# A change to a kernel

A Trainium2 kernel in raw Bass. Each change is traced through the code before it is run; then its result is given, and at the end why.

## The inputs

From the reference program:

~~~python
D_MODEL = 1024
BATCH = 1
SEQ = 256
DEPTH = 2
A_HEAD_DIM = 64
A_Q_HEADS = 8
A_KV_HEADS = 2
WINDOW = 128
ROPE_THETA = 10000.0
B_HEADS = 4
B_HEAD_DIM = 128
B_CONV = 4
B_CHUNK = 64
LRU_WIDTH = D_MODEL
LRU_BLOCKS = 4
LRU_CONV = 4
LRU_C = 8.0
D_FF = 4 * D_MODEL
A_Q_W = A_Q_HEADS * A_HEAD_DIM
A_KV_W = A_KV_HEADS * A_HEAD_DIM
B_W = B_HEADS * B_HEAD_DIM
HYB_SPLITS = (A_Q_W, A_KV_W, A_KV_W, 3 * B_W, B_W, B_HEADS, B_HEADS)
HYB_PROJ = A_Q_W + 2 * A_KV_W + 4 * B_W + 2 * B_HEADS
MIX_W = A_Q_W + B_W
N_HYB = (DEPTH + 1) // 2
N_REC = DEPTH // 2
DN_ALPHA = (2 * DEPTH) ** 0.25
DN_BETA = (8 * DEPTH) ** -0.25
LN_EPS = 1e-5
NORM_EPS = 1e-6
GRID_W = 64
CTX_LEN = 256
D_FF_2 = 4 * D_MODEL
N_MOD = 6
MLA_HEADS = 8
QK_NOPE = 64
QK_ROPE = 32
QK_DIM = QK_NOPE + QK_ROPE
V_DIM = 64
MLA_WIDTH = MLA_HEADS * V_DIM
Q_LORA = 256
KV_LORA = 128
AXIS_DIM = QK_ROPE // 2
Q_BLOCK = 128
SM_SCALE = 1.0 / math.sqrt(QK_DIM)
CONF_WIDTH = 256
CONF_K = 31
SC_WIDTH = 256
SC_K = 3
def setup_inputs(seed=0):
    out = dict(first_inputs(seed))
    for name, value in second_inputs(seed + 1).items():
        if name != "x":
            out[name + "_2"] = value
    return out
def setup_inputs(seed=0):
    import zlib
    import numpy as np
    out = dict(_drawn_inputs(seed))
    spreads = {}
    factors = {'hyb_sinks': 8.0,
     'hyb_a_log': 3.805,
     'hyb_norm_w': 8.0,
     'rec_conv_b': 3.165,
     'rec_b_a': 8.0,
     'rec_b_x': 8.0,
     'g_post_mix_2': 2.843,
     'g_post_mlp_2': 2.924,
     'g_q_2': 8.0,
     'g_kv_2': 3.548,
     'conf_dw_b_2': 7.486,
     'conf_ln_g_2': 4.164,
     'conf_ln_b_2': 8.0,
     'g_branch_2': 2.721}
    for name, (base, spread) in spreads.items():
        noise = np.random.default_rng([zlib.crc32(name.encode()), seed]).standard_normal(out[name].shape)
        drawn = base * np.exp(spread * noise) if base else spread * noise
        out[name] = __import__('jax').numpy.asarray(drawn.astype(out[name].dtype))
    for name, factor in factors.items():
        out[name] = (out[name] * factor).astype(out[name].dtype)
    return out
~~~

## The kernel

This version passes the check below. Parts that the changes do not touch are left out, as marked.

~~~python
import math
import numpy as np
import concourse.bass as bass
from concourse import mybir
F32 = mybir.dt.float32
F32R = mybir.dt.float32r
ALU = mybir.AluOpType
ACT = mybir.ActivationFunctionType
AX = mybir.AxisListType
P = 128
D = 1024
KT = D // P
SEQ = 256
CTX = 256
TB = SEQ + CTX
D_FF = 4096
DEPTH = 2
QUARTERS = D_FF // D
# ... lines 19 to 21 left out
A_DH = 64
# ... lines 23 to 28 left out
QK = 96
NOPE = 64
DV = 64
SM_SCALE = 1.0 / math.sqrt(QK)
# ... lines 33 to 36 left out
SPLIT_SLOTS = 4
LEAD = SPLIT_SLOTS - 1
FIRST = 2
BANKS = 4
# ... lines 41 to 62 left out
MOD_INDEX = {u: m for m, u in enumerate(u for r in MOD_RANGE.values() for u in r)}
# ... lines 64 to 82 left out
def _columns(widths):
    at, out = 0, {}
    for name, width in widths:
        out[name] = at
        at += width
    return out, at
SCOL, N_SHARED = _columns(_SHARED)
HCOL, N_HYB = _columns(_HYB)
def program(nc, xT_in, ctxT_in, weights, params_in, shared_in, hyb_in, out):
    psum = nc.alloc_psum_tensor("psum", [P, 8, 512], F32)
    MODBANK = 7
    raw_ring = nc.alloc_sbuf_tensor("raw_ring", [P, RAW_SLOTS, D], F32)
    hi_ring = nc.alloc_sbuf_tensor("hi_ring", [P, SPLIT_SLOTS, D], F32R)
    lo_ring = nc.alloc_sbuf_tensor("lo_ring", [P, SPLIT_SLOTS, D], F32R)
    x = nc.alloc_sbuf_tensor("x", [P, KT, TB], F32)
    X_AT = (nc.sbuf_base + 31) // 32 * 32
    x_hi = nc.alloc_sbuf_tensor("x_hi", [P, KT, TB], F32R)
    x_lo = nc.alloc_sbuf_tensor("x_lo", [P, KT, TB], F32R)
    par = nc.alloc_sbuf_tensor("par", [P, N_PARAMS], F32)
    shared = nc.alloc_sbuf_tensor("shared", [P, N_SHARED], F32)
    ones = nc.alloc_sbuf_tensor("ones", [P, P], F32)
    eps = nc.alloc_sbuf_tensor("eps", [P, 2], F32)
    stat = nc.alloc_sbuf_tensor("stat", [P, TB], F32)
# ... lines 106 to 113 left out
    nc.alloc_sbuf_tensor("lam_place", [P, 6, KT], F32)
    SOFT_AT = (nc.sbuf_base + 31) // 32 * 32
    nc.alloc_sbuf_tensor("soft_place", [P, 4, 32], F32)
# ... lines 117 to 119 left out
    END = nc.sbuf_usable_end
    class Region:
        def __init__(self, start, end):
            self.at, self.end = start, end
        def __call__(self, name, shape, dtype=F32):
            n = 4 * int(np.prod(shape[1:]))
            t = nc.alloc_sbuf_tensor_at(name, shape, dtype, offset=self.at)
            self.at += (n + 31) // 32 * 32
            assert self.at <= self.end, (name, self.at, self.end)
# ... lines 129 to 139 left out
    h_pad_at = r.at
    h_pad = r("h_pad", [P, 12, SEQ + B_TAPS - 1])
    h_pad_end = r.at
# ... lines 143 to 151 left out
    h_late = r.at
    h_vb = r("h_vb", [P, PAIRS, P])
    h_kbe_at = r.at
# ... lines 155 to 189 left out
    def bank(b, n=512):
        return psum[:, b, 0:n]
# ... lines 192 to 200 left out
    consts_set, split_hi, x_ready = sem("consts_set"), sem("split_hi"), sem("x_ready")
    pe_step, act_step, dve_step = sem("pe_step"), sem("act_step"), sem("dve_step")
    flags = {}
    def flag(name):
        if name not in flags:
            flags[name] = sem(name)
        return flags[name]
# ... lines 208 to 220 left out
        now["exp"] = False
    HYB_TILES = 12
    def lo_split(dve, u, n=None):
        n = u if n is None else n
        dve.wait_ge(hi_ready, n + 1)
        nc.vector.tensor_tensor(lo_ring[:, u % SPLIT_SLOTS, :], raw_ring[:, u % RAW_SLOTS, :],
                                hi_ring[:, u % SPLIT_SLOTS, :].bitcast(F32), ALU.subtract).then_inc(lo_ready, 1)
    def next_lo(dve, u):
        if u + LEAD < UNITS:
            lo_split(dve, u + LEAD)
    def unit(pe, u, hi, lo, T, first=None, n=None, turn=None):
        n = u if n is None else n
        turn = u // BANKS if turn is None else turn
        pe.wait_ge(lo_ready, n + 1)
        if u >= BANKS:
            pe.wait_ge(drained[u % BANKS], turn)
        s = u % SPLIT_SLOTS
        for k in range(KT):
            if first:
                first(k)
            w_hi, w_lo = hi_ring[:, s, k * P:(k + 1) * P], lo_ring[:, s, k * P:(k + 1) * P]
            nc.tensor.matmul(bank(u % BANKS, T), w_hi, hi[:, k, 0:T], start=(k == 0), stop=False)
# ... lines 243 to 262 stand in the diff
    def wait_drained(engine, u, turn=None):
        engine.wait_ge(drained[u % BANKS], (u // BANKS if turn is None else turn) + 1)
    def turn_group(pe, g):
        pe.wait_ge(flag("rows_read"), g + 1)
        if g:
            pe.wait_ge(flag("group_copied"), g)
        for j in range(2):
            c = 256 + 8 * (g % 4) + 4 * j
            last = nc.tensor.transpose(psum[:, MODBANK, c:c + 4], mod_rows[0:4, j * P:(j + 1) * P], ident[0:4, 0:4])
        last.then_inc(flag("group_turned"), 1)
    def mods(pe, place):
        for u in MOD_RANGE[place]:
            g, half = divmod(MOD_INDEX[u], 2)
            pe.wait_ge(lo_ready, u + 1)
            pe.wait_ge(drained[u % BANKS], u // BANKS)
            if half == 0 and g:
                pe.wait_ge(flag("rows_read"), g)
                if g >= 2:
                    pe.wait_ge(flag("group_copied"), g - 1)
            for k in range(4):
                q = 4 * half + k
                w_hi, w_lo = (ring[:, u % SPLIT_SLOTS, 2 * k * P:2 * (k + 1) * P] for ring in (hi_ring, lo_ring))
                nc.tensor.matmul(psum[0:4, MODBANK, 0:2 * P], cond[:, q, 0:4], w_hi, start=(q == 0), stop=False)
                last = nc.tensor.matmul(psum[0:2, MODBANK, 0:2 * P], cond[:, q, 0:2], w_lo, start=False,
# ... lines 287 to 319 left out
    def hyb_pe(pe):
# ... lines 321 to 327 left out
        for u in range(HYB_IN):
            unit(pe, u, x_hi, x_lo, SEQ, first=(lambda k: pe.wait_ge(x_ready, k + 1)) if u == 0 else None)
# ... lines 330 to 339 left out
            if u in (12, 16):
# ... lines 341 to 343 left out
                for i in range(4):
                    last = nc.tensor.matmul(cells(5, 4, SEQ)[:, i, :], ones[:, :], h_sq[:, i, :], start=True, stop=True)
# ... lines 346 to 388 left out
        for level in range(1, len(DN_BLOCKS)):
            for part, half in enumerate(HALVES):
# ... lines 391 to 396 left out
            for part, half in enumerate(HALVES):
# ... lines 398 to 403 left out
            for part, half in enumerate(HALVES):
# ... lines 405 to 438 left out
        for h in range(B_HEADS):
            last = nc.tensor.matmul(cells(0, B_HEADS, SEQ)[:, h, :], ones[:, :], h_sq[:, h, :], start=True, stop=True)
# ... lines 441 to 472 left out
        for u in range(U_HOUT, U_HOUT + KT):
            unit(pe, u, x_hi, x_lo, SEQ, first=(lambda k: pe.wait_ge(flag("merged"), 2)) if u == U_HOUT else None)
    def hyb_act(act, link):
# ... lines 476 to 480 left out
        nc.scalar.activation(cond[:, :, 0:2], silu_c[:, :, :], ACT.Copy).then_inc(flag("cond_hi"), 1)
        act.wait_ge(x_loaded, 16)
        for k in range(KT):
            nc.scalar.activation(x_hi[:, k, 0:SEQ], x[:, k, 0:SEQ], ACT.Copy).then_inc(split_hi, 1)
# ... lines 485 to 495 left out
        def conv_rstd(n):
# ... lines 497 to 500 left out
            link(nc.scalar.activation(h_rs[:, :, :].rearrange("p a b -> p (a b)"), psum[:, 5:7, :].rearrange("p a b -> p (a b)"),
                                      ACT.Ln, bias=eps[:, 1:2]))
            exp_set()
            nc.scalar.activation(h_rs[:, :, :], h_rs[:, :, :], ACT.Exp, scale=-0.5).then_inc(flag("banks56_read"), 1)
        pending = []
        for u in range(HYB_IN):
            wait_unit(act, u)
            if u < HYB_TILES:
                nc.scalar.activation(h_pad[:, u, B_TAPS - 1:], bank(u % BANKS, SEQ), ACT.Copy).then_inc(drained[u % BANKS], 1)
                if 1 <= u <= 4:
                    silu(u - 1)
            elif u < 17:
                nc.scalar.activation(h_qk[:, u - 12, :], bank(u % BANKS, SEQ), ACT.Copy).then_inc(drained[u % BANKS], 1)
            elif u == 17:
                nc.scalar.activation(h_vT[:, :], bank(u % BANKS, SEQ), ACT.Copy).then_inc(drained[u % BANKS], 1)
# ... lines 516 to 518 left out
            if u == 1:
# ... lines 520 to 523 left out
                nc.scalar.activation(row2(BETA), h_lg[:, :, 0:4], ACT.Exp, scale=-1.0).then_inc(flag("exp_abs"), 1)
# ... lines 525 to 528 left out
            if u == 11:
                act.wait_ge(flag("decay_in"), 1)
                exp_set()
                nc.scalar.activation(h_decay[:, :, :], h_decay[:, :, :], ACT.Exp, scale=-1.0).then_inc(flag("exp_g"), 1)
# ... lines 533 to 546 left out
        nc.scalar.activation(h_v[:, :, :], cells(0, 2, P), ACT.Copy).then_inc(flag("v_rows_read"), 1)
        act.wait_ge(flag("AT_ps"), 1)
        nc.scalar.activation(h_AT[:, :, :], cells(5, PAIRS, P), ACT.Copy).then_inc(flag("AT_ready"), 1)
        act.wait_ge(flag("qkT_ps"), 1)
        nc.scalar.activation(h_qkT[:, :, :], cells(3, PAIRS, P), ACT.Copy).then_inc(flag("qkT_ready"), 1)
        for level in range(1, len(DN_BLOCKS)):
            for dst, b, done, ready in ((h_Q, 0, "MT_ps", "MT_ready"), (h_TT, 5, "TT_ps", "TT_ready")):
                for part, half in enumerate(HALVES):
                    act.wait_ge(flag(done), 2 * level + part - 1)
                    nc.scalar.activation(dst[:, half[0]:half[-1] + 1, :], cells(b + part, PAIRS // 2, P), ACT.Copy).then_inc(flag(ready), 1)
        act.wait_ge(flag("u_ps"), 1)
        nc.scalar.activation(h_u[:, :, :], cells(0, PAIRS, P), ACT.Copy).then_inc(flag("u_ready"), 1)
        act.wait_ge(flag("S_ps"), 1)
        nc.scalar.activation(h_S[:, :, :], cells(3, 4, P), ACT.Copy).then_inc(flag("S_ready"), 1)
# ... lines 561 to 564 left out
        link(nc.scalar.activation(h_rs[:, :, :], cells(0, 4, SEQ), ACT.Ln, bias=eps[:, 1:2], scale=1.0 / P))
        exp_set()
        nc.scalar.activation(h_rs[:, :, :], h_rs[:, :, :], ACT.Exp, scale=-0.5).then_inc(flag("o_rstd"), 1)
        for f in range(2):
            act.wait_ge(flag("a_max"), f + 1)
            for i in range(8):
# ... lines 571 to 573 left out
                nc.scalar.activation(part, part, ACT.Exp, bias=h_soft[:, 1, i:i + 1],
# ... lines 575 to 578 left out
            nc.scalar.activation(h_pT[:, :, :].rearrange("p t c -> p (t c)").rearrange("p (j c) -> p j c", c=P), cells(2, 12, P),
                                 ACT.Copy).then_inc(flag("a_pT_ready"), 1)
        act.wait_ge(flag("o_gated"), 1)
        nc.scalar.activation(x_hi[:, 4:8, 0:SEQ], h_o, ACT.Copy).then_inc(flag("merged_hi"), 1)
        act.wait_ge(flag("a_out_ps"), 2)
        nc.scalar.activation(x_hi[:, 0:4, 0:SEQ], cells(5, 4, SEQ), ACT.Copy).then_inc(flag("merged_hi"), 1)
    def hyb_dve(dve, link):
        link(nc.vector.memset(ones[:, :], 1.0))
        link(nc.vector.memset(eps[:, 0:1], LN_EPS))
        nc.vector.memset(eps[:, 1:2], EPS).then_inc(consts_set, 1)
# ... lines 589 to 591 left out
        for k in range(KT):
            dve.wait_ge(split_hi, k + 1)
            nc.vector.tensor_tensor(x_lo[:, k, 0:SEQ], x[:, k, 0:SEQ], x_hi[:, k, 0:SEQ].bitcast(F32), ALU.subtract).then_inc(x_ready, 1)
# ... lines 595 to 598 left out
        nc.vector.tensor_tensor(cond[:, :, 2:4], silu_c[:, :, :], cond[:, :, 0:2].bitcast(F32), ALU.subtract).then_inc(flag("cond_split"), 1)
# ... lines 600 to 627 left out
        for u in range(HYB_IN):
# ... lines 629 to 635 left out
            if u == 6:
                dve.wait_ge(flag("cumsum"), 1)
                link(nc.vector.tensor_copy(row(G), psum[:, 4, 16:24]))
                for p in range(PAIRS):
                    last = nc.vector.tensor_scalar(h_gb[:, p, :], ones[:, :], row(G, p, p + 1), None, ALU.mult)
                last.then_inc(flag("gb_ready"), 1)
            if u == 10:
                dve.wait_ge(flag("g_rows"), 1)
                rows = cells(5, PAIRS, P)
                for p in range(PAIRS):
                    nc.vector.tensor_scalar(h_decay[:, p, :], rows[:, p, :], row(G, p, p + 1), 0.0, ALU.subtract, ALU.max)
                nc.vector.tensor_tensor(row(TAIL, 0, 4), rows[:, 0:4, P - 1], row(G, 0, 4), ALU.subtract).then_inc(flag("decay_in"), 1)
# ... lines 648 to 682 left out
        link(nc.vector.tensor_tensor(h_T[:, :, :], bc(ident, PAIRS), h_T[:, :, :], ALU.subtract))
        dve.wait_ge(flag("AT_ready"), 1)
        link(nc.vector.tensor_tensor(h_TT[:, :, :], h_AT[:, :, :], bc(hc("up"), PAIRS), ALU.mult))
        nc.vector.tensor_tensor(h_TT[:, :, :], bc(ident, PAIRS), h_TT[:, :, :], ALU.subtract).then_inc(flag("T_ready"), 1)
# ... lines 687 to 692 left out
        for level in range(1, len(DN_BLOCKS)):
# ... lines 694 to 698 left out
            for part, half in enumerate(HALVES):
                dve.wait_ge(flag("TMT_ps"), 2 * level + part - 1)
                c = slice(half[0], half[-1] + 1)
                nc.vector.tensor_tensor(h_T[:, c, :], h_T[:, c, :], cells(2 + part, PAIRS // 2, P), ALU.subtract).then_inc(flag("T_ready"), 1)
# ... lines 703 to 709 left out
        nc.vector.tensor_tensor(h_vn[:, :, :], h_u[:, B_HEADS:, :], cells(4, 4, P), ALU.subtract).then_inc(flag("vn_ready"), 1)
# ... lines 711 to 718 left out
        for f in range(2):
# ... lines 720 to 728 left out
            nc.vector.tensor_tensor(two(3), bc(sinks, 2), two(0), ALU.subtract)
# ... lines 730 to 734 left out
            for b, part in enumerate((h_p[:, :, 0:P], h_p[:, :, P:3 * P])):
# ... lines 736 to 740 left out
        nc.vector.tensor_tensor(x_lo[:, 4:8, 0:SEQ], h_o, x_hi[:, 4:8, 0:SEQ].bitcast(F32), ALU.subtract).then_inc(flag("merged"), 1)
        dve.wait_ge(flag("merged_hi"), 2)
        nc.vector.tensor_tensor(x_lo[:, 0:4, 0:SEQ], cells(5, 4, SEQ), x_hi[:, 0:4, 0:SEQ].bitcast(F32),
                                ALU.subtract).then_inc(flag("merged"), 1)
# ... lines 745 to 760 left out
    def norm_pe(pe, n, T, mean=None):
        if mean:
            for k in range(KT):
                wait_drained(pe, mean[1] + k)
                last = nc.tensor.matmul(bank(4, T), ones[:, :], y[:, k, 0:T], start=(k == 0), stop=(k == KT - 1))
            last.then_inc(flag("mean_ps"), 1)
            mods(pe, f"mean{mean[0]}")
        for k in range(KT):
            pe.wait_ge(flag("norm_sq"), KT * n + k + 1)
            last = nc.tensor.matmul(bank(5, T), ones[:, :], sq[:, k, 0:T], start=(k == 0), stop=(k == KT - 1))
# ... lines 771 to 775 left out
    def norm_rstd_act(act, link, n, T, e):
        act.wait_ge(flag("norm_sum"), n + 1)
        exp_set()
        link(nc.scalar.activation(stat[:, 0:T], bank(5, T), ACT.Ln, bias=eps[:, e:e + 1], scale=1.0 / D))
        exp_set()
        nc.scalar.activation(rstd[:, 0:T], stat[:, 0:T], ACT.Exp, scale=-0.5).then_inc(flag("norm_rstd"), 1)
    def squares_act(act, n, T, src, name, at):
        for k in range(KT):
            act.wait_ge(flag(name), at + k + 1)
            nc.scalar.activation(sq[:, k, 0:T], src[:, k, 0:T], ACT.Square).then_inc(flag("norm_sq"), 1)
    def split_act(act, s, T, src):
        for k in range(KT):
            act.wait_ge(flag("normed_f32"), KT * s + k + 1)
            nc.scalar.activation(x_hi[:, k, 0:T], src[:, k, 0:T], ACT.Copy).then_inc(split_hi, 1)
    def split_dve(dve, s, k, T, src):
        dve.wait_ge(split_hi, KT * (s + 1) + k + 1)
        nc.vector.tensor_tensor(x_lo[:, k, 0:T], src[:, k, 0:T], x_hi[:, k, 0:T].bitcast(F32), ALU.subtract).then_inc(x_ready, 1)
    LN_AFTER = (1, 3, 5, 7)
    def layer_norm_dve(dve, link, n, ln, g, b, s):
        T = SEQ
# ... lines 796 to 800 left out
        for k in range(KT):
# ... lines 802 to 806 left out
            else:
                last.then_inc(flag("normed_f32"), 1)
                if k:
                    split_dve(dve, s, k - 1, T, x)
                if k in LN_AFTER:
                    pass_mod(dve, MOD_RANGE[f"norm{ln}"][LN_AFTER.index(k)])
        if s is not None:
            split_dve(dve, s, KT - 1, T, x)
# ... lines 815 to 818 left out
    def modulated_dve(dve, link, n, T, l, part, s):
        dve.wait_ge(flag("norm_rstd"), n + 1)
        for k in range(KT):
# ... lines 822 to 825 left out
            last.then_inc(flag("normed_f32"), 1)
            if k:
                split_dve(dve, s, k - 1, T, y)
        split_dve(dve, s, KT - 1, T, y)
# ... lines 830 to 837 left out
    def mlp_pe(pe, m, base, T, s):
        with pe.Fori(0, QUARTERS) as i:
            turn = lambda u: i * 4 + u // BANKS
            first_units(pe, base, x_hi, x_lo, T, lambda k: pe.wait_ge(x_ready, KT * (s + 1) + k + 1), i * 16 + base, turn)
            for u in range(base + FIRST, base + KT):
                unit(pe, u, x_hi, x_lo, T, n=i * 16 + u, turn=turn(u))
            for j in range(KT):
                u = base + KT + j
                unit(pe, u, hid_hi, hid_lo, T,
                     first=(lambda k: pe.wait_ge(flag("hidden_ready"), i * KT + (KT * QUARTERS * m + k + 1))) if j == 0 else None,
                     n=i * 16 + u, turn=turn(u))
    def mlp_act(act, m, base, T):
        with act.Fori(0, QUARTERS) as i:
            for j in range(KT):
                u = base + j
                turn = i * 4 + u // BANKS
# ... lines 854 to 857 left out
                wait_drained(act, u, turn)
                nc.scalar.activation(hid_hi[:, j, 0:T], relu[:, j % 2, 0:T], ACT.Square).then_inc(flag("hidden_hi"), 1)
    def mlp_dve(dve, m, base, T):
        with dve.Fori(0, QUARTERS) as i:
            for j in range(KT):
# ... lines 863 to 866 left out
                nc.vector.tensor_tensor(hid_lo[:, j, 0:T], relu2[:, j % 2, 0:T], hid_hi[:, j, 0:T].bitcast(F32),
                                        ALU.subtract).then_inc(flag("hidden_ready"), 1)
# ... lines 869 to 886 left out
    def rec_pe(pe, s):
        first_units(pe, U_REC, x_hi, x_lo, SEQ, lambda k: pe.wait_ge(x_ready, KT * (s + 1) + k + 1))
        for u in range(U_REC + FIRST, U_REC + KT):
            unit(pe, u, x_hi, x_lo, SEQ)
        for b in range(GATES):
# ... lines 892 to 897 left out
            for g, dst in enumerate((bank(u % BANKS), bank(4 + b % 2))):
                for m in range(2):
                    o = dst[:, m * SEQ:(m + 1) * SEQ]
                    for k in range(2):
                        c = (g * 4 + m * 2 + k) * P
                        w_hi, w_lo = hi_ring[:, u % SPLIT_SLOTS, c:c + P], lo_ring[:, u % SPLIT_SLOTS, c:c + P]
                        nc.tensor.matmul(o, w_hi, r_hi[:, 2 * b + k, :], start=(k == 0), stop=False)
                        nc.tensor.matmul(o, w_hi, r_lo[:, 2 * b + k, :], start=False, stop=False)
                        last = nc.tensor.matmul(o, w_lo, r_hi[:, 2 * b + k, :], start=False, stop=(k == 1))
            last.then_inc(unit_done, 1)
        mods(pe, "gates")
        for u in range(U_RGELU, U_RGELU + KT):
            unit(pe, u, x_hi, x_lo, SEQ)
        mods(pe, "scan")
        first_units(pe, U_ROUT, x_hi, x_lo, SEQ, lambda k: pe.wait_ge(x_ready, KT * (s + 2) + k + 1))
        for u in range(U_ROUT + FIRST, U_ROUT + KT):
            unit(pe, u, x_hi, x_lo, SEQ)
    def rec_act(act, link, s):
# ... lines 916 to 919 left out
        for k in range(KT + 1):
            if k < KT:
                u = U_REC + k
                wait_unit(act, u)
                nc.scalar.activation(r_pad[:, k, B_TAPS - 1:], bank(u % BANKS, SEQ), ACT.Copy).then_inc(drained[u % BANKS], 1)
            if k:
                act.wait_ge(flag("r_conv"), k)
                nc.scalar.activation(r_hi[:, k - 1, :], r_x[:, k - 1, :], ACT.Copy).then_inc(flag("r_hi_ready"), 1)
        for b in range(GATES):
            u = U_GATES + b
            wait_unit(act, u)
            for m in range(2):
                k = 2 * b + m
                other_set()
                last = nc.scalar.activation(r_t[:, k, :], bank(u % BANKS)[:, m * SEQ:(m + 1) * SEQ], ACT.Sigmoid, bias=pcol("b_a", k))
            last.then_inc(drained[u % BANKS], 1)
            for m in range(2):
                k = 2 * b + m
                other_set()
                last = nc.scalar.activation(r_i[:, k, :], bank(4 + b % 2)[:, m * SEQ:(m + 1) * SEQ], ACT.Sigmoid, bias=pcol("b_x", k))
# ... lines 940 to 942 left out
            for k in (2 * b, 2 * b + 1):
                other_set()
                nc.scalar.activation(r_s[:, k, :], r_t[:, k, :], ACT.Tanh, scale=r_lam[:, 5, k:k + 1]).then_inc(flag("r_tanh"), 1)
        act.wait_ge(flag("r_tanh"), KT)
        for k in range(KT):
            exp_set()
            nc.scalar.activation(r_t[:, k, :], r_t[:, k, :], ACT.Exp, scale=r_lam[:, 4, k:k + 1]).then_inc(flag("r_decay"), 1)
        for h in range(2):
            c = slice(4 * h, 4 * h + 4)
            other_set()
            nc.scalar.activation(r_s[:, c, :], r_s[:, c, :], ACT.Sqrt, scale=-1.0).then_inc(flag("r_sqrt"), 1)
# ... lines 954 to 959 left out
    def rec_dve(dve, link, s):
# ... lines 961 to 970 left out
        def lo(k):
            dve.wait_ge(flag("r_hi_ready"), k + 1)
            nc.vector.tensor_tensor(r_lo[:, k, :], r_x[:, k, :], r_hi[:, k, :].bitcast(F32), ALU.subtract).then_inc(flag("r_ready"), 1)
        for k in range(KT):
# ... lines 975 to 983 left out
            if k:
                lo(k - 1)
            next_lo(dve, u)
        lo(KT - 1)
# ... lines 988 to 1005 left out
        for k in range(KT):
            wait_drained(dve, U_RGELU + k)
            nc.vector.tensor_tensor(r_q[:, k, :], r_q[:, k, :], r_gate[:, k, :], ALU.mult).then_inc(flag("normed_f32"), 1)
        for k in range(KT):
            if k == 0:
                wait_unit(dve, U_RGELU + KT - 1)
            split_dve(dve, s + 1, k, SEQ, r_q)
# ... lines 1013 to 1023 left out
    c_u_at = r.at
# ... lines 1025 to 1027 left out
    c_b = r("c_b", [P, 2, TB])
    c_K = r("c_K", [P, HEADS, TB])
    c_Q_at = r.at
    c_Q = r("c_Q", [P, HEADS, TB])
    c_att_sq = Region(c_Q_at, END)("c_att_sq", [P, 4, TB])
    c_sq = Region(c_u_at, END)("c_sq", [P, 2, TB])
    r = Region(Y0, M0)
    c_kv = r("c_kv", [P, TB])
    c_kr = r("c_kr", [P, TB])
    c_q = r("c_q", [P, 2, TB])
    c_o = r("c_o", [P, 4, TB])
    r = Region(X0, X0 + 2 * KT * TB * 4)
    c_qh = r("c_qh", [P, 2, TB], F32R)
    c_ql = r("c_ql", [P, 2, TB], F32R)
    c_kh = r("c_kh", [P, TB], F32R)
    c_kl = r("c_kl", [P, TB], F32R)
    c_v = r("c_v", [P, 4, TB])
    c_pT = r("c_pT", [P, 2, 2 * TB])
    c_stat = r("c_stat", [P, TB])
    c_rstd = r("c_rstd", [P, TB])
    c_p = Region(X0, X0 + 4 * TB * 4)("c_p", [P, 2, 2, TB])
    c_soft = nc.alloc_sbuf_tensor_at("c_soft", [P, 4, 32], F32, offset=SOFT_AT)
    c_sq3 = Region(Y0 + 4 * TB * 4, M0)("c_sq3", [P, 3, TB])
# ... lines 1051 to 1056 stand in the diff
            self.l = l
            self.base = U_L2 + l * L2_UNITS
            self.T = TB if l == 0 else SEQ
            self.S = self.T // SEQ
            self.split = 4 + 3 * l
            self.norm = 4 + 4 * l
            self.updated = KT + 2 * KT * l
            self.heads = [(st, h) for st in range(self.S) for h in range(HEADS)]
            self.at = 0 if l == 0 else 2 * HEADS
            self.hooks = dict(zip(range(8, 15) if l == 0 else range(2, 9), STEPS))
            self.taps = 4 if l == 0 else 8
            self.jobs = 2 * HEADS + 4
        def width(self, name):
            return TB if name in ("kv", "kr") else self.T
    def l2_pe(pe, L):
        l, T, S = L.l, L.T, L.S
        assert all(L.width(name) == T for name in ORDER[:FIRST])
        first_units(pe, L.base, x_hi, x_lo, T, lambda k: pe.wait_ge(x_ready, KT * (L.split + 1) + k + 1))
        for j, name in enumerate(ORDER):
            if j >= FIRST:
                unit(pe, L.base + j, x_hi, x_lo, L.width(name))
            if j == KV_SUM:
                pe.wait_ge(flag("kvq_sq"), 3 * l + 1)
                nc.tensor.matmul(bank(4, TB), ones[:, :], c_sq3[:, 0, :], start=True, stop=True).then_inc(flag("kv_sum"), 1)
                wait_drained(pe, L.base + ORDER.index("kr"))
                nc.tensor.matmul(psum[0:QK, 6, 0:SEQ], sc("rot2")[0:QK, 0:QK], c_kr[0:QK, 0:SEQ], start=True,
                                 stop=True).then_inc(flag("kr_rot"), 1)
            if j == Q_SUM:
                pe.wait_ge(flag("kvq_sq"), 3 * l + 3)
                nc.tensor.matmul(bank(5, T), ones[:, :], c_sq3[:, 1, 0:T], start=True, stop=False)
                nc.tensor.matmul(bank(5, T), ones[:, :], c_sq3[:, 2, 0:T], start=False, stop=True).then_inc(flag("q_sum"), 1)
# ... lines 1088 to 1098 left out
        for h in range(HEADS):
            o = place(job + h)[0:NOPE, 0:TB]
            w_hi, w_lo = (ring[:, s, h * NOPE:(h + 1) * NOPE] for ring in (hi_ring, lo_ring))
            nc.tensor.matmul(o, w_hi, c_kh[:, :], start=True, stop=False)
            nc.tensor.matmul(o, w_hi, c_kl[:, :], start=False, stop=False)
            nc.tensor.matmul(o, w_lo, c_kh[:, :], start=False, stop=True).then_inc(flag("job_done"), 1)
        for t in range(4):
            o = place(job + HEADS + t)
            c = slice(t * P, (t + 1) * P)
            w_hi, w_lo = (ring[:, s, 512:1024] for ring in (hi_ring, lo_ring))
            nc.tensor.matmul(o, c_kh[:, c], w_hi, start=True, stop=False)
            nc.tensor.matmul(o, c_kh[:, c], w_lo, start=False, stop=False)
            nc.tensor.matmul(o, c_kl[:, c], w_hi, start=False, stop=True).then_inc(unit_done if t == 3 else flag("job_done"), 1)
        for half in range(2):
# ... lines 1113 to 1116 left out
            for h in range(4):
                o = place(job + HEADS + 4 + 4 * half + h)[0:QK, 0:T]
                for k in range(2):
                    c = (2 * h + k) * QK
                    w_hi, w_lo = hi_ring[:, s, c:c + QK], lo_ring[:, s, c:c + QK]
                    nc.tensor.matmul(o, w_hi, c_qh[:, k, 0:T], start=(k == 0), stop=False)
                    nc.tensor.matmul(o, w_hi, c_ql[:, k, 0:T], start=False, stop=False)
                    last = nc.tensor.matmul(o, w_lo, c_qh[:, k, 0:T], start=False, stop=(k == 1))
# ... lines 1125 to 1136 left out
        def scores(i):
            st, h = L.heads[i]
            first, n = keys(st)
            if i == 4:
                pe.wait_ge(flag("q_rotated"), 2 * l + 2)
            if i >= 2:
                pe.wait_ge(flag("p_exp"), 2 * (L.at + i - 1))
            for b in range(2):
                q = c_Q[0:QK, h, st * SEQ + b * P:st * SEQ + (b + 1) * P]
                last = nc.tensor.matmul(psum[:, 2 * (i % 2) + b, 0:n * P], q, c_K[0:QK, h, first * P:(first + n) * P], start=True, stop=True)
            last.then_inc(flag("s_ps"), 1)
        def turned(i):
            n = keys(L.heads[i][0])[1]
            if i:
                pe.wait_ge(flag("pT_ready"), L.at + i)
            pe.wait_ge(flag("p_ready"), L.at + i + 1)
# ... lines 1153 to 1156 left out
        def out_of(i):
            st, h = L.heads[i]
            first, n = keys(st)
            if i == 0:
                pe.wait_ge(flag("q_rotated"), 2 * l + 2)
            if i % 2 == 0 and i:
                pe.wait_ge(flag("o_heads_read"), L.at // 2 + i // 2)
            pe.wait_ge(flag("pT_ready"), L.at + i + 1)
            r0 = (h % 2) * DV
            o = psum[r0:r0 + DV, 6, 0:SEQ]
            for k in range(n):
                last = nc.tensor.matmul(o, c_v[:, first + k, h * DV:(h + 1) * DV], c_pT[:, i % 2, k * SEQ:(k + 1) * SEQ],
                                        start=(k == 0), stop=(k == n - 1))
            last.then_inc(flag("o_head"), 1)
        def branch_pe(step):
            if step == "conf_mean":
                pe.wait_ge(flag("branches_done"), l + 1)
                for i in range(2):
                    last = nc.tensor.matmul(bank(7, T), ones[:, :], c_conf[:, i, 0:T], start=(i == 0), stop=(i == 1))
                last.then_inc(flag("conf_mean_ps"), 1)
            if step in ("sums", "again"):
                n = 3 * l + (1 if step == "sums" else 3)
                if step == "again":
                    pe.wait_ge(flag("sc_rstd"), l + 1)
                pe.wait_ge(flag("branch_sq"), n)
                for i in range(2):
                    last = nc.tensor.matmul(bank(7, T), ones[:, :], c_sq[:, i, 0:T], start=(i == 0), stop=(i == 1))
                last.then_inc(flag("branch_sum"), 1)
            if step == "rstd":
                pe.wait_ge(flag("branch_sq"), 3 * l + 2)
                pe.wait_ge(flag("branch_rstd"), 2 * l + 1)
                for i in range(2):
                    last = nc.tensor.matmul(bank(7, T), ones[:, :], c_b[:, i, 0:T], start=(i == 0), stop=(i == 1))
                last.then_inc(flag("sc_sum"), 1)
        scores(0)
        scores(1)
        for i in range(len(L.heads)):
            if i in L.hooks:
                branch_pe(L.hooks[i])
            turned(i)
            if i + 2 < len(L.heads):
                scores(i + 2)
            if i:
                out_of(i - 1)
# ... lines 1201 to 1212 stand in the diff
        l, T, S = L.l, L.T, L.S
        for j, name in enumerate(ORDER):
            u = L.base + j
            i = int(name[1]) if name[1] in "01" else 0
            if j in (KV_SUM + 1, Q_SUM + 1):
                which = "kv" if j == KV_SUM + 1 else "q"
                W, b, n = (TB, 4, P) if which == "kv" else (T, 5, 2 * P)
                act.wait_ge(flag(which + "_sum"), l + 1)
                if which == "q":
                    act.wait_ge(flag("kvq_normed"), 3 * l + 1)
                exp_set()
                link(nc.scalar.activation(stat[:, 0:W], bank(b, W), ACT.Ln, bias=eps[:, 1:2], scale=1.0 / n))
                exp_set()
                nc.scalar.activation(rstd[:, 0:W], stat[:, 0:W], ACT.Exp, scale=-0.5).then_inc(flag("kvq_rstd"), 1)
            if name[0] in "ah":
                continue
            wait_unit(act, u)
            W = L.width(name)
            dst, f = {"g": (c_conf[:, i, 0:W], ACT.Sigmoid), "c": (c_sc[:, i, 0:W], ACT.Copy), "b": (c_b[:, i, 0:W], ACT.Copy),
                      "q": (c_q[:, i, 0:W], ACT.Copy), "k": ((c_kv if name == "kv" else c_kr)[:, 0:W], ACT.Copy)}[name[0]]
            if name in ("kv", "q0", "q1"):
                n = ("kv", "q0", "q1").index(name)
# ... lines 1235 to 1240 left out
        nc.scalar.activation(c_kh[:, :], c_kv[:, :], ACT.Copy).then_inc(flag("kvq_hi"), 1)
        for k in range(2):
            act.wait_ge(flag("kvq_normed"), 3 * l + 2 + k)
            nc.scalar.activation(c_qh[:, k, 0:T], c_q[:, k, 0:T], ACT.Copy).then_inc(flag("kvq_hi"), 1)
        for j in range(L.jobs):
            ends = (HEADS + 3, HEADS + 7, HEADS + 11)
            if j in ends:
                wait_unit(act, L.base + L2_IN + ends.index(j))
# ... lines 1249 to 1257 left out
            nc.scalar.activation(*args, ACT.Copy).then_inc(flag("job_read"), 1)
# ... lines 1259 to 1261 left out
        def exp(i):
            n = 4 if L.heads[i][0] == 0 else 2
            act.wait_ge(flag("s_max"), L.at + i + 1)
            if i >= 2:
                act.wait_ge(flag("pT_ps"), L.at + i - 1)
            for b in range(2):
                c = slice(2 * i + b, 2 * i + b + 1)
                exp_set()
                nc.scalar.activation(c_p[:, i % 2, b, 0:n * P], psum[:, 2 * (i % 2) + b, 0:n * P], ACT.Exp, bias=c_soft[:, 1, c],
                                     scale=SM_SCALE, accum_out=c_soft[:, 2, c]).then_inc(flag("p_exp"), 1)
        def branch_act(step):
# ... lines 1273 to 1279 left out
            if step in ("rstd", "last"):
                act.wait_ge(flag("branch_sum"), 2 * l + (1 if step == "rstd" else 2))
                exp_set()
                link(nc.scalar.activation(stat[:, 0:T], bank(7, T), ACT.Ln, bias=eps[:, 1:2], scale=1.0 / (2 * P)))
                exp_set()
                nc.scalar.activation(rstd[:, 0:T], stat[:, 0:T], ACT.Exp, scale=-0.5).then_inc(flag("branch_rstd"), 1)
            if step == "rstd":
                act.wait_ge(flag("sc_sum"), l + 1)
                exp_set()
                link(nc.scalar.activation(c_stat[:, 0:T], bank(7, T), ACT.Ln, bias=eps[:, 1:2], scale=1.0 / (2 * P)))
                exp_set()
                nc.scalar.activation(c_rstd[:, 0:T], c_stat[:, 0:T], ACT.Exp, scale=-0.5).then_inc(flag("sc_rstd"), 1)
            if step == "silu":
                for i in range(2):
                    act.wait_ge(flag("conf_scaled"), 2 * l + i + 1)
                    other_set()
                    link(nc.scalar.activation(c_conf[:, i, 0:T], c_conf[:, i, 0:T], ACT.Silu, scale=pcol("conf_g", 2 * l + i),
                                              bias=pcol("conf_beta", 2 * l + i)))
                    last = nc.scalar.activation(c_sq[:, i, 0:T], c_conf[:, i, 0:T], ACT.Square)
                last.then_inc(flag("branch_sq"), 1)
        exp(0)
        exp(1)
        for i in range(len(L.heads)):
            if i in L.hooks:
                branch_act(L.hooks[i])
            n = 4 if L.heads[i][0] == 0 else 2
            act.wait_ge(flag("pT_ps"), L.at + i + 1)
            if i >= 2:
                act.wait_ge(flag("o_head"), L.at + i - 1)
            nc.scalar.activation(c_pT[:, i % 2, 0:n * SEQ], cells(4, 8, P)[:, 0:2 * n, :].rearrange("p a b -> p (a b)"),
                                 ACT.Copy).then_inc(flag("pT_ready"), 1)
            if i + 2 < len(L.heads):
                exp(i + 2)
# ... lines 1313 to 1328 stand in the diff
            wait_unit(act, u)
            nc.scalar.activation(y[:, k, 0:T], bank(u % BANKS, T), ACT.Copy).then_inc(flag("y_ready"), 1)
            nc.scalar.activation(sq[:, k, 0:T], bank(u % BANKS, T), ACT.Square).then_inc(flag("norm_sq"), 1)
            act.wait_ge(flag("y_ready"), KT * l + k + 1)
            act.wait_ge(flag("norm_sq"), KT * (L.norm + 1) + k + 1)
            act.sem_inc(drained[u % BANKS], 1)
    def merged(k, T):
        return c_o[:, k, 0:T] if k < 4 else (c_conf[:, k - 4, 0:T] if k < 6 else c_sc[:, k - 6, 0:T])
    tap_done = []
    def l2_dve(dve, link, L):
        l, T, S = L.l, L.T, L.S
        link(nc.vector.memset(c_u[:, :, :, 0:PAD], 0.0))
        link(nc.vector.memset(c_u[:, :, :, PAD + SEQ:], 0.0))
        link(nc.vector.memset(c_ch[:, :, :, 0:1], 0.0))
        link(nc.vector.memset(c_ch[:, :, :, SEQ + 1:], 0.0))
        if l:
            dve.wait_ge(flag("norm_sum"), L.norm + 1)
        def split(ap):
            return ap.rearrange("p (s t) -> p s t", s=S)
        R = slice(NOPE, QK)
        cos2, sin2 = sc("cos2", SEQ)[R, :], sc("sin2", SEQ)[R, :]
        taps = []
        def conf_tap(i, j):
            acc, src = split(c_conf[:, i, 0:T]), c_u[:, i, 0:S, j:j + SEQ]
# ... lines 1353 to 1356 left out
        def sc_tap(i, j):
            acc, src = split(c_sc[:, i, 0:T]), c_ch[:, i, 0:S, j:j + SEQ]
# ... lines 1359 to 1363 left out
        def do_taps(n):
            for _ in range(min(n, len(taps))):
                f, i, j = taps.pop(0)
                other = next((q for q, t in enumerate(taps) if t[:2] != (f, i)), 0)
# ... lines 1368 to 1374 left out
        for j, name in enumerate(ORDER):
            u = L.base + j
            i = int(name[1]) if name[1] in "01" else 0
            if name[0] in "ah":
                wait_drained(dve, u - 1)
                wait_unit(dve, u)
                src = split(bank(u % BANKS, T))
                if name[0] == "a":
                    nc.vector.tensor_tensor(c_u[:, i, 0:S, PAD:PAD + SEQ], src, split(c_conf[:, i, 0:T]),
# ... lines 1384 to 1386 left out
                else:
                    nc.vector.tensor_tensor(c_ch[:, i, 0:S, 1:1 + SEQ], src, split(c_sc[:, i, 0:T]),
# ... lines 1389 to 1392 left out
            if j == KV_SUM + 2:
                dve.wait_ge(flag("kvq_rstd"), 2 * l + 1)
                wait_drained(dve, L.base + ORDER.index("kv"))
# ... lines 1396 to 1403 left out
            if j == Q_SUM + 3:
                dve.wait_ge(flag("kvq_rstd"), 2 * l + 2)
                wait_drained(dve, L.base + ORDER.index("q1"))
# ... lines 1407 to 1412 left out
        nc.vector.tensor_tensor(c_kl[:, :], c_kv[:, :], c_kh[:, :].bitcast(F32), ALU.subtract).then_inc(flag("kv_split"), 1)
        for k in range(2):
            dve.wait_ge(flag("kvq_hi"), 3 * l + 2 + k)
            nc.vector.tensor_tensor(c_ql[:, k, 0:T], c_q[:, k, 0:T], c_qh[:, k, 0:T].bitcast(F32), ALU.subtract).then_inc(flag("q_split"), 1)
# ... lines 1417 to 1419 left out
        def top(i):
            n = 4 if L.heads[i][0] == 0 else 2
            dve.wait_ge(flag("s_ps"), L.at + i + 1)
# ... lines 1423 to 1425 left out
        def normalised(i):
            n = 4 if L.heads[i][0] == 0 else 2
            dve.wait_ge(flag("p_exp"), 2 * (L.at + i + 1))
# ... lines 1429 to 1433 left out
        def pair_out(i):
            if i >= 0 and i % 2:
                st, h = L.heads[i]
                dve.wait_ge(flag("o_head"), L.at + i + 1)
                nc.vector.tensor_copy(c_o[:, h // 2, st * SEQ:(st + 1) * SEQ], bank(6, SEQ)).then_inc(flag("o_heads_read"), 1)
        def branch_dve(step):
# ... lines 1440 to 1449 left out
            if step == "silu":
                dve.wait_ge(flag("branch_rstd"), 2 * l + 1)
# ... lines 1452 to 1454 left out
                for i in range(2):
                    nc.vector.scalar_tensor_tensor(c_sc[:, i, 0:T], c_sc[:, i, 0:T], pcol("g_branch", KT * l + 6 + i), c_rstd[:, 0:T],
                                                   ALU.mult, ALU.mult).then_inc(flag("branch_normed"), 1)
            if step == "last":
                dve.wait_ge(flag("branch_rstd"), 2 * l + 2)
                for i in range(2):
                    nc.vector.scalar_tensor_tensor(c_conf[:, i, 0:T], c_conf[:, i, 0:T], pcol("g_branch", KT * l + 4 + i), rstd[:, 0:T],
                                                   ALU.mult, ALU.mult).then_inc(flag("branch_normed"), 1)
        def rotate(g):
            dve.wait_ge(flag("q_rot"), 2 * l + g + 1)
            q = c_Q[R, 4 * g:4 * g + 4, 0:SEQ]
            turned = psum[R, 4 + 2 * g:6 + 2 * g, :].rearrange("p b c -> p (b c)").rearrange("p (h t) -> p h t", h=4)
            t = normed[R, :, :].rearrange("p a b -> p (a b)").rearrange("p (h t) -> p h t", h=4)
            four = lambda ap: ap.unsqueeze(1).broadcast_to([QK - NOPE, 4, SEQ])
            link(nc.vector.tensor_tensor(t, turned, four(sin2), ALU.mult))
            link(nc.vector.tensor_tensor(q, q, four(cos2), ALU.mult))
            link(nc.vector.tensor_tensor(q, q, t, ALU.add))
            dve.sem_inc(flag("q_rotated"), 1)
        rotate(0)
        top(0)
        top(1)
        normalised(0)
        rotate(1)
        for i in range(len(L.heads)):
            if i in L.hooks:
                branch_dve(L.hooks[i])
            if i + 1 < len(L.heads):
                normalised(i + 1)
            if i + 2 < len(L.heads):
                top(i + 2)
            pair_out(i - 1)
            do_taps(L.taps)
# ... lines 1487 to 1504 stand in the diff
            next_lo(dve, u)
    def coef_dve(dve, link):
        copy_group(dve, MOD_UNITS // 2 - 1)
        dve.wait_ge(flag("group_copied"), MOD_UNITS // 2)
        for l in range(DEPTH):
            n = N_MOD * KT
            c = coef[:, l].rearrange("p m k s -> p (m k) s")
            sums = mod_sums[:, 4 * n * l:4 * n * (l + 1)].rearrange("p (m a s) -> p m a s", a=2, s=2)
            link(nc.vector.tensor_tensor(c, sums[:, :, 0], sums[:, :, 1], ALU.add))
            link(nc.vector.tensor_tensor(c, c, pcol("b_mod", n * l, n).unsqueeze(2).broadcast_to([P, n, 2]), ALU.add))
            for part, g in ((1, "g_pre_mix"), (4, "g_pre_mlp")):
                gain = pcol(g, KT * l, KT).unsqueeze(2).broadcast_to([P, KT, 2])
                link(nc.vector.scalar_tensor_tensor(coef[:, l, part], coef[:, l, part], 1.0, gain, ALU.add, ALU.mult))
            for part, g in ((2, "g_post_mix"), (5, "g_post_mlp")):
                gain = pcol(g, KT * l, KT).unsqueeze(2).broadcast_to([P, KT, 2])
                link(nc.vector.tensor_tensor(coef[:, l, part], coef[:, l, part], gain, ALU.mult))
    LAYERS = [Layer(l) for l in range(DEPTH)]
    with nc.Block() as block:
        @block.sync
        def _(sp):
            def first_turn(a, b):
                for s in range(a, b):
# ... lines 1527 to 1571 left out
        def _(act):
# ... lines 1573 to 1589 left out
            for L in LAYERS:
                squares_act(act, L.norm, TB, x, "x_updated", L.updated - KT)
                norm_rstd_act(act, link, L.norm, TB, 1)
                split_act(act, L.split, TB, y)
# ... lines 1594 to 1597 left out
                split_act(act, L.split + 2, L.T, y)
# ... lines 1599 to 1605 left out
        def _(dve):
# ... lines 1607 to 1618 left out
            for L in LAYERS:
                modulated_dve(dve, link, L.norm, TB, L.l, 0, L.split)
                l2_dve(dve, link, L)
                gated_dve(dve, link, L.norm + 1, L.T, L.l, 2)
                modulated_dve(dve, link, L.norm + 2, L.T, L.l, 3, L.split + 2)
                dve.wait_ge(x_ready, KT * (L.split + 4))
# ... lines 1625 to 1628 left out
        def _(pe):
# ... lines 1630 to 1637 left out
            for L in LAYERS:
# ... lines 1639 to 1642 left out
                mlp_pe(pe, 2 + L.l, L.base + L2_IN + 3 + KT, L.T, L.split + 2)
# ... lines 1644 to 1660 left out
def _weight_stream(i):
# ... lines 1662 to 1665 left out
    for t in range(4):
        heads = np.concatenate([w[:, t * A_DH:(t + 1) * A_DH], w[:, (t + 4) * A_DH:(t + 5) * A_DH]], axis=1)
        s += _column_units(heads, 0, 1)
# ... lines 1669 to 1704 left out
def _params(i):
    bc = lambda v: np.broadcast_to(np.asarray(v).reshape(1, -1), (P, np.size(v)))
    conv = lambda w, order: np.asarray(w).reshape(w.shape[0], -1, P)[:, order].transpose(2, 1, 0).reshape(P, -1)
    both = lambda name: np.concatenate([_tiles(i[name][l]) for l in range(DEPTH)], axis=1)
# ... lines 1709 to 1727 left out
def _constants():
# ... lines 1729 to 1751 left out
    cos2, sin2, rot2 = np.ones((P, SEQ), f), np.zeros((P, SEQ), f), np.zeros((P, P), f)
# ... lines 1753 to 1780 left out
~~~

## The check

Each version is built for the chip and then run in the instruction-level simulator with its race detector on. The run must end, and the outputs must be finite and agree with the reference within bounds. A version can fail by a data race, a semaphore race, a deadlock, NaN or inf, wrong values, a read of memory that it has not written, or a refusal by the build. The simulator fills memory that was never written with NaN and refuses most reads of bytes that still belong to an earlier tile. The race detector takes semaphore waits and drains, with what follows from them, as order. Queue order serves between TensorE's matmuls and transposes, except in the row-tile case below; on another engine it does not order a compute instruction's write after an earlier compute instruction's read, whatever the distance. It also counts as data races, when nothing orders them, two engines on one PSUM bank and 32-partition quadrant, reads included; two matmuls from different row tiles of one tiling mode into one bank and quadrant; and two Pool instructions in which different Q7 cores both read or both write the same 16 partitions, the cores being counted from each operand's start partition. A wait on an engine's compute instruction covers its earlier compute instructions. Most reads of SBUF or PSUM bytes last written under another tensor's name are refused, padding included.

## Change 1, to the kernel above

~~~diff
--- before.py
+++ after.py
@@ -243,20 +243,20 @@
             nc.tensor.matmul(bank(u % BANKS, T), w_hi, lo[:, k, 0:T], start=False, stop=False)
             last = nc.tensor.matmul(bank(u % BANKS, T), w_lo, hi[:, k, 0:T], start=False, stop=(k == KT - 1))
         last.then_inc(unit_done, 1)
-    def first_units(pe, u, hi, lo, T, first, n=None, turn=lambda u: u // BANKS):
+    def first_units(pe, u, hi, lo, T, first, n=None, turn=lambda u: u // BANKS, order=range(KT)):
         n = u if n is None else n
         pe.wait_ge(lo_ready, n + FIRST)
         for v in range(u, u + FIRST):
             pe.wait_ge(drained[v % BANKS], turn(v))
-        for k in range(KT):
+        for k in order:
             first(k)
             for v in range(u, u + FIRST):
                 s = v % SPLIT_SLOTS
                 w_hi, w_lo = hi_ring[:, s, k * P:(k + 1) * P], lo_ring[:, s, k * P:(k + 1) * P]
-                nc.tensor.matmul(bank(v % BANKS, T), w_hi, hi[:, k, 0:T], start=(k == 0), stop=False)
+                nc.tensor.matmul(bank(v % BANKS, T), w_hi, hi[:, k, 0:T], start=(k == order[0]), stop=False)
                 nc.tensor.matmul(bank(v % BANKS, T), w_hi, lo[:, k, 0:T], start=False, stop=False)
-                last = nc.tensor.matmul(bank(v % BANKS, T), w_lo, hi[:, k, 0:T], start=False, stop=(k == KT - 1))
-                if k == KT - 1:
+                last = nc.tensor.matmul(bank(v % BANKS, T), w_lo, hi[:, k, 0:T], start=False, stop=(k == order[-1]))
+                if k == order[-1]:
                     last.then_inc(unit_done, 1)
     def wait_unit(engine, u, n=None):
         engine.wait_ge(unit_done, (u if n is None else n) + 1)
@@ -1051,6 +1051,7 @@
     CONF_TAPS = [(i, j) for i in range(2) for j in range(CONF_K)]
     ORDER = ["g0", "a0", "g1", "a1", "kv", "kr", "q0", "q1", "c0", "h0", "c1", "h1", "b0", "b1"]
     KV_SUM, Q_SUM = 6, 9
+    WO_ORDER = [4, 5, 6, 7, 0, 1, 2, 3]
     STEPS = ["conf_mean", "center", "sums", "rstd", "silu", "again", "last"]
     class Layer:
         def __init__(self, l):
@@ -1201,12 +1202,13 @@
         out_of(len(L.heads) - 1)
         if len(L.heads) in L.hooks:
             branch_pe(L.hooks[len(L.heads)])
+        pe.wait_ge(flag("branch_rstd"), 2 * l + 2)
         for i in range(4):
             pe.wait_ge(flag("attn_sq"), 4 * l + i + 1)
-            last = nc.tensor.matmul(bank(6, T), ones[:, :], c_att_sq[:, i, 0:T], start=(i == 0), stop=(i == 3))
+            last = nc.tensor.matmul(bank(7, T), ones[:, :], c_att_sq[:, i, 0:T], start=(i == 0), stop=(i == 3))
         last.then_inc(flag("attn_sum"), 1)
         out = L.base + L2_IN + 3
-        first_units(pe, out, x_hi, x_lo, T, lambda k: pe.wait_ge(x_ready, KT * (L.split + 2) + k + 1))
+        first_units(pe, out, x_hi, x_lo, T, lambda k: pe.wait_ge(x_ready, KT * (L.split + 2) + WO_ORDER.index(k) + 1), order=WO_ORDER)
         for u in range(out + FIRST, out + KT):
             unit(pe, u, x_hi, x_lo, T)
     def l2_act(act, link, L):
@@ -1313,16 +1315,20 @@
         if len(L.heads) in L.hooks:
             branch_act(L.hooks[len(L.heads)])
         for i in range(4):
-            act.wait_ge(flag("o_heads_read"), (L.at + len(L.heads)) // 2)
+            act.wait_ge(flag("o_heads_read"), (L.at + len(L.heads)) // 2 - 3 + i)
             nc.scalar.activation(c_att_sq[:, i, 0:T], c_o[:, i, 0:T], ACT.Square).then_inc(flag("attn_sq"), 1)
+        act.wait_ge(flag("branch_normed"), 4 * (l + 1))
+        for k in WO_ORDER[0:2]:
+            nc.scalar.activation(x_hi[:, k, 0:T], merged(k, T), ACT.Copy).then_inc(split_hi, 1)
         act.wait_ge(flag("attn_sum"), l + 1)
-        act.wait_ge(flag("branch_normed"), 4 * (l + 1))
         exp_set()
-        link(nc.scalar.activation(stat[:, 0:T], bank(6, T), ACT.Ln, bias=eps[:, 1:2], scale=1.0 / (4 * P)))
+        link(nc.scalar.activation(stat[:, 0:T], bank(7, T), ACT.Ln, bias=eps[:, 1:2], scale=1.0 / (4 * P)))
         exp_set()
         nc.scalar.activation(rstd[:, 0:T], stat[:, 0:T], ACT.Exp, scale=-0.5).then_inc(flag("attn_rstd"), 1)
-        for k in range(KT):
-            act.wait_ge(flag("normed_f32"), KT * (L.split + 1) + k + 1)
+        for k in WO_ORDER[2:4]:
+            nc.scalar.activation(x_hi[:, k, 0:T], merged(k, T), ACT.Copy).then_inc(split_hi, 1)
+        for i, k in enumerate(WO_ORDER[4:]):
+            act.wait_ge(flag("normed_f32"), KT * (L.split + 1) + i + 1)
             nc.scalar.activation(x_hi[:, k, 0:T], merged(k, T), ACT.Copy).then_inc(split_hi, 1)
         for k in range(KT):
             u = L.base + L2_IN + 3 + k
@@ -1487,18 +1493,22 @@
         pair_out(len(L.heads) - 1)
         if len(L.heads) in L.hooks:
             branch_dve(L.hooks[len(L.heads)])
+        dve.wait_ge(flag("branch_normed"), 4 * (l + 1))
+        for i, k in enumerate(WO_ORDER[:4]):
+            dve.wait_ge(split_hi, KT * (L.split + 2) + i + 1)
+            nc.vector.tensor_tensor(x_lo[:, k, 0:T], merged(k, T), x_hi[:, k, 0:T].bitcast(F32), ALU.subtract).then_inc(x_ready, 1)
         dve.wait_ge(flag("attn_rstd"), l + 1)
+        def attn_lo(k):
+            dve.wait_ge(split_hi, KT * (L.split + 2) + 4 + k + 1)
+            nc.vector.tensor_tensor(x_lo[:, k, 0:T], c_o[:, k, 0:T], x_hi[:, k, 0:T].bitcast(F32), ALU.subtract).then_inc(x_ready, 1)
         for k in range(4):
             nc.vector.scalar_tensor_tensor(c_o[:, k, 0:T], c_o[:, k, 0:T], pcol("g_branch", KT * l + k), rstd[:, 0:T], ALU.mult,
                                            ALU.mult).then_inc(flag("normed_f32"), 1)
-        for k in range(4):
-            split_dve(dve, L.split + 1, k, T, c_o)
-        dve.wait_ge(flag("branch_normed"), 4 * (l + 1))
+            if k:
+                attn_lo(k - 1)
+        attn_lo(3)
         for k in range(4, KT):
             dve.sem_inc(flag("normed_f32"), 1)
-        for k in range(4, KT):
-            dve.wait_ge(split_hi, KT * (L.split + 2) + k + 1)
-            nc.vector.tensor_tensor(x_lo[:, k, 0:T], merged(k, T), x_hi[:, k, 0:T].bitcast(F32), ALU.subtract).then_inc(x_ready, 1)
         for k in range(KT):
             u = L.base + L2_IN + 3 + k
             wait_unit(dve, u)
~~~

### Trace

1. Hunks in the diff's order.
 - `first_units`: new `order=range(KT)`. The trip order, `start`, `stop` and the `unit_done` increment now follow it. It touches banks `v % 4`, the rings and `hi`/`lo`.
 - `WO_ORDER = [4, 5, 6, 7, 0, 1, 2, 3]` is added.
 - `l2_pe`: new wait `branch_rstd` >= 2l+2. The attention sum moves from bank 6 to bank 7. The output projection uses `order=WO_ORDER` with `x_ready` indexed by position.
 - `l2_act`: staggered `o_heads_read` waits, `branch_normed` awaited earlier, `x_hi` chunks 4, 5 written before `attn_sum`, chunks 6, 7 after the `rstd` Exp, then 0 to 3.
 - `l2_dve`: `x_lo` chunks 4 to 7 come before the `attn_rstd` wait, then scaling pipelined with `attn_lo`. The four `sem_inc`s on `normed_f32` come last.

2. `first_units`. With the default, `order[0]` = 0 and `order[-1]` = 7, so the other callers are unchanged; `mlp_pe` passes `n` and `turn` positionally, ahead of `order`. With WO_ORDER the first trip is k=4 with `start=True`, a middle trip k=0 has `start=False`, and the last k=3 has `stop=True` and increments `unit_done`. The first write in each bank clears its bits. Two groups are open at once, in banks `out % 4` and `(out+1) % 4`, which are different banks. This closes.

3. Can the staggered `o_heads_read` counts let ACT read an unfinished `c_o`? Layer 0: `L.at`=0, 16 heads, counts 5, 6, 7, 8. `pair_out` stores `c_o[:, h // 2, st * SEQ:...]`; pair number is 4*st + h//2 + 1, so chunk i is complete at 5+i. Layer 1: `L.at`=16, 8 heads, (24)//2-3+i = 9..12, and chunk i completes at 8+i+1. The counts are exact.

4. `c_att_sq` lies at `c_Q_at`, so its four chunks cover `c_Q` heads 0 to 3. Squares now start before the last pair is out. Can `scores` still be reading `c_Q`? ACT's loop ended with `act.wait_ge(flag("pT_ps"), L.at + i + 1)` for the last i; PE issued `scores(15)` at trip 13, before `turned(15)`. A wait on a PE instruction covers earlier ones, so every `c_Q` read is done. In layer 1 `scores(7)` likewise precedes `turned(7)`. The rotation's writes precede these scores through `q_rotated`. This closes.

5. Bank 7. Who used it before the attention sum? `conf_mean`, `sums`, `rstd` and `again`; the last reader is ACT's "last" Ln, followed by the Exp that increments `branch_rstd`. Per layer there is one such increment at "rstd" and one at "last", so 2l+2 is the second. The added `pe.wait_ge(flag("branch_rstd"), 2 * l + 2)` puts the Ln's read before PE's write. The Trainium skill (PSUM) makes a collision a matter of bank and quadrant, and by this wait the previous reader has finished. DVE's `pair_out` reads bank 6, no longer shared with this sum. The `rotate(1)` read of banks 6 and 7 finished before the heads could be scored past i=4. Later uses of bank 7 come in the next layer, after the projection; `first_units` waits for all eight `x_ready` values, the last of which follow ACT's reading Ln through `attn_rstd`. This closes.

6. Can that PE wait deadlock? Layer 1 hooks are 2..8, with 8 handled after the loop. ACT's "last" needs `branch_sum` 2l+2, which PE supplies at "again", i=7. ACT runs "last" before its squares, and needs nothing from PE's attention sum. Layer 0 runs "last" at i=14. DVE's "last" needs only `branch_rstd`. No cycle forms.

7. The early `x_hi` writes overlay other tensors. `x_hi`/`x_lo` are 16384 bytes each. On the reading that X0 (its line is left out) is `X_AT`, from X0: `c_qh` 0, `c_ql` 4096, `c_kh` 8192, `c_kl` 10240, `c_v` 12288, `c_pT` 20480, `c_stat` 28672, `c_rstd` 30720.
 - `x_hi[4]`, `x_hi[5]` cover `c_kh`, `c_kl`; their readers are the PE jobs and the DVE split, all before the scores, covered by `pT_ps`.
 - `x_hi[6]`, `x_hi[7]` cover `c_v[0:2]`; the readers are `out_of`. ACT's final `o_heads_read` wait (8 or 12) follows DVE's wait for the last `o_head`, so they are done.
 - `x_hi[0:4]` covers `c_p`, read by the transposes before the last `pT_ps`.

8. The early `x_lo` writes. `x_lo[4]`, `x_lo[5]` cover the second slot of `c_pT`; DVE waited for the last `o_head` in `pair_out(len(L.heads) - 1)`, so PE's reads are done. `x_lo[6]` covers `c_stat`, last read by the Exp that increments `sc_rstd`; DVE's `split_hi` wait covers that earlier ACT instruction. `x_lo[7]` covers `c_rstd`, which DVE itself read in "silu". Queue order would not serve for a DVE write after a DVE read, but `dve.wait_ge(flag("branch_normed"), 4 * (l + 1))` waits for those very reads (two from "silu", two from "last"). `x_lo[0:4]` covers `c_v[2:4]` and the first `c_pT` slot, also past the last `o_head`. This closes.

9. Counts. `split_hi` from KT*(split+2): chunks 4, 5 give +1, +2; 6, 7 give +3, +4; 0..3 give +5..+8. DVE waits i+1 and then 4+k+1, which match. `x_ready`: DVE emits 4, 5, 6, 7, 0, 1, 2, 3, and PE waits index+1: k=4 waits +1, k=0 waits +5, k=3 waits +8. `normed_f32`: ACT waits +1..+4 for chunks 0..3, from the four scaling instructions.
 - Could the trailing `sem_inc`s satisfy these waits early? They follow `attn_lo(3)`, whose wait needs split +8, hence all four scaling increments already counted. The total of eight is kept for the next `split_act`.

10. Same-engine order and shared scratch. DVE scaling reads `c_o` written by `pair_out` and overwrites what ACT squared: `attn_rstd` covers both, as ACT waited for the last `o_heads_read`. `attn_lo(k)` reads `c_o` written by scaling: the `split_hi` wait follows ACT's `normed_f32` wait. ACT overwrites `rstd`, which DVE's "last" read: `branch_normed` is still waited on ACT first. ACT overwrites `stat`, which its own "last" Exp read: `attn_sum` comes from PE, which waited for `branch_rstd`, so that Exp is finished.

11. Liveness and what follows. ACT: `branch_normed`, chunks 4, 5, `attn_sum`, Exp, chunks 6, 7, then `normed_f32`. DVE: needs +1..+4, then `attn_rstd`, then scaling. `attn_lo(0)` runs after scaling 1 and needs only scaling 0 and ACT's copy. PE's sum needs only squares and `branch_rstd`. No wait points backward. `y` overlays `c_o`; ACT writes `y` after `unit_done`, which needs `x_ready` +8 and so every `attn_lo` read. Where the `lo` splits of the first two output units are issued is left out; the diff moves no `next_lo`.

12. All operands are SBUF or one PSUM source, with F32R outputs as in the existing copies, so nothing new is illegal. Only summation order changes the values. The riskiest access is the early `x_lo[7]` write over `c_rstd`, closed by DVE's `branch_normed` wait; next is bank 7, closed by `branch_rstd` 2l+2. The counts agree in both layers, so the forecast is a pass.

Verdict before the run: it passes the check (chance of passing: 91 in 100).

### Result

The version passed the check. It also gave the right result on a Trainium2 chip.

## Why change 1 passed

A near version failed with a data race:

~~~text
PsumBankConflict: PSUM bank conflict (core 0): DVE READ(psum) and the earlier PE WRITE(psum) both use PSUM bank 6, partitions 0-31, and nothing orders them: the earlier instruction is PE instruction #6351 and engine DVE is only synchronized with PE instructions through #6348.
Prior Instruction I-10142 :  PE Matmult wait:S[attn_sq]>=3 out=[dt.float32@psum_set+3072:[[4096, 128], [1, 512]]] in=[dt.float32@c_att_sq_105_set+1024:[[2048, 128], [1, 512]], dt.float32@ones_set:[[128, 128], [1, 128]]] start_tensor_calc=False stop_tensor_calc=False tile_size=(128, 128) tile_position=(0, 0) 
[cut]
~~~

From that version to this one:

~~~diff
--- before.py
+++ after.py
@@ -1203,7 +1203,8 @@
         if len(L.heads) in L.hooks:
             branch_pe(L.hooks[len(L.heads)])
+        pe.wait_ge(flag("branch_rstd"), 2 * l + 2)
         for i in range(4):
             pe.wait_ge(flag("attn_sq"), 4 * l + i + 1)
-            last = nc.tensor.matmul(bank(6, T), ones[:, :], c_att_sq[:, i, 0:T], start=(i == 0), stop=(i == 3))
+            last = nc.tensor.matmul(bank(7, T), ones[:, :], c_att_sq[:, i, 0:T], start=(i == 0), stop=(i == 3))
         last.then_inc(flag("attn_sum"), 1)
         out = L.base + L2_IN + 3
@@ -1322,5 +1323,5 @@
         act.wait_ge(flag("attn_sum"), l + 1)
         exp_set()
-        link(nc.scalar.activation(stat[:, 0:T], bank(6, T), ACT.Ln, bias=eps[:, 1:2], scale=1.0 / (4 * P)))
+        link(nc.scalar.activation(stat[:, 0:T], bank(7, T), ACT.Ln, bias=eps[:, 1:2], scale=1.0 / (4 * P)))
         exp_set()
         nc.scalar.activation(rstd[:, 0:T], stat[:, 0:T], ACT.Exp, scale=-0.5).then_inc(flag("attn_rstd"), 1)
~~~

The squares now start before `pair_out` is finished. ACT waits `(L.at + len(L.heads)) // 2 - 3 + i`, which in layer 0 is 5, 6, 7 and 8. The sums of chunks 0 to 2 can therefore reach PE before DVE has copied the eighth pair out of `bank(6, SEQ)`. What keeps this right is `last = nc.tensor.matmul(bank(7, T), ones[:, :], c_att_sq[:, i, 0:T], ...)`. The line `pe.wait_ge(flag("branch_rstd"), 2 * l + 2)` in turn places it after ACT's "last" Ln, the previous reader of bank 7.

The near version kept `bank(6, T)`. Its message names a DVE read and PE instruction #6351, I-10142, which waits `attn_sq>=3`: l = 0, i = 2. DVE was synchronized with PE only through #6348. The DVE instruction is not named. It is likely the copy in `pair_out(15)`, since chunk 2's square already needs seven pairs read.

In the kernel before the change, every square waited for `(L.at + len(L.heads)) // 2`, so all copies out of bank 6 preceded the sum. The deciding rule comes from the message and the check: two engines on one bank and 32-partition quadrant need an order. The Trainium skill's PSUM page says the same.

The trace in hindsight. Step 5 decided it: bank 6 is "no longer shared with this sum", and `branch_rstd` 2l+2 orders bank 7. Step 3's counts (5 to 8, then 9 to 12) recount correctly and show why bank 6 would have been unsafe, a link the trace did not spell out.

Step 8 is false in "waits for those very reads (two from "silu", two from "last")". Only the two "silu" instructions read `c_rstd`; the two from "last" read `rstd`. The wait for 4(l+1) still covers both.

Step 7 assumed X0, whose line is left out, and step 8's overlay rests on it. Step 11 leaves open the `lo` splits of the first output units. The pass shows that neither caused a fault in the simulator's run; it does not show what the left-out lines say.

To carry over. When a wait for all of a bank's readers is split into per-chunk waits, check whether a later matmul still writes that bank before the last reader. If the sum moves to another bank, find that bank's previous reader and the wait that covers it.
